# A change to a kernel

A Trainium2 kernel in Tile for eight cores. Each change is traced through the code before it is run; then its result is given, and at the end why.

## The inputs

From the reference program:

~~~python
D_MODEL = 1024
BATCH = 1
SEQ = 128
DEPTH = 1
DEC_BATCH = 1
DEC_SEQ = 1024
PAST_LEN = 128
GRID_W = 64
CHUNK = 128
D_G = 1024
G_HEADS = 8
G_DIM = D_G // G_HEADS
D_RNN = 1024
LRU_HEADS = 16
LRU_DIM = D_RNN // LRU_HEADS
CONV_W = 4
CONV_PAD_L = 2
LRU_C = 8.0
D_FF = 4 * D_MODEL
N_MOD = 6
EPS = 1e-6
SPLITS = [D_G, 2 * D_G, 2 * D_G + D_RNN, 2 * D_G + 2 * D_RNN, 2 * D_G + 2 * D_RNN + D_MODEL]
IN_COLS = 2 * D_G + 2 * D_RNN + 2 * D_MODEL
kernel_name = "hybrid_gmlp_rglru_diffusion_step"
_drawn_inputs = setup_float32
def setup_float32(seed: int = 0) -> dict:
    key = jax.random.key(0)
    ks = jax.random.split(key, 32)
    nrm = lambda k, s, sc: jax.random.normal(k, s, jnp.float32) * sc
    p_lam = jax.random.uniform(ks[20], (DEPTH, 2, D_RNN), jnp.float32, 0.9, 0.999)
    return {
        'x_prompt': nrm(ks[0], (BATCH, SEQ, D_MODEL), 1.0),
        'x_sample': nrm(ks[1], (DEC_BATCH, DEC_SEQ, D_MODEL), 1.0),
        'state_lru': nrm(ks[2], (DEC_BATCH, DEPTH, 2, D_RNN), 0.5),
        'c': nrm(ks[3], (DEC_BATCH, D_MODEL), 1.0),
        'c_ctx': nrm(ks[4], (D_MODEL,), 1.0),
        'w_ada': nrm(ks[5], (DEPTH, D_MODEL, N_MOD * D_MODEL), 0.5 * D_MODEL ** -0.5),
        'b_ada': nrm(ks[6], (DEPTH, N_MOD * D_MODEL), 0.01),
        'g_pre_mix': 1.0 + nrm(ks[7], (DEPTH, D_MODEL), 0.05),
        'g_post_mix': 1.0 + nrm(ks[8], (DEPTH, D_MODEL), 0.05),
        'g_pre_mlp': 1.0 + nrm(ks[9], (DEPTH, D_MODEL), 0.05),
        'g_post_mlp': 1.0 + nrm(ks[10], (DEPTH, D_MODEL), 0.05),
        'w_in': nrm(ks[11], (DEPTH, D_MODEL, IN_COLS), D_MODEL ** -0.5),
        'g_sgu': 1.0 + nrm(ks[12], (DEPTH, D_G), 0.05),
        'w_sp': nrm(ks[13], (DEPTH, G_HEADS, CHUNK, CHUNK), CHUNK ** -0.5),
        'b_sp': 1.0 + nrm(ks[14], (DEPTH, G_HEADS, CHUNK), 0.05),
        'conv_w': nrm(ks[15], (DEPTH, CONV_W, D_RNN), CONV_W ** -0.5),
        'conv_b': nrm(ks[16], (DEPTH, D_RNN), 0.01),
        'w_ra': nrm(ks[17], (DEPTH, 2, LRU_HEADS, LRU_DIM, LRU_DIM), LRU_DIM ** -0.5),
        'b_ra': nrm(ks[18], (DEPTH, 2, D_RNN), 0.1),
        'w_ri': nrm(ks[19], (DEPTH, 2, LRU_HEADS, LRU_DIM, LRU_DIM), LRU_DIM ** -0.5),
        'b_ri': nrm(ks[21], (DEPTH, 2, D_RNN), 0.1),
        'lam': jnp.log(p_lam) - jnp.log1p(-p_lam),
        'w_br_g': nrm(ks[22], (DEPTH, D_G, D_MODEL), D_G ** -0.5),
        'w_br_r': nrm(ks[23], (DEPTH, D_RNN, D_MODEL), D_RNN ** -0.5),
        'w_out': nrm(ks[24], (DEPTH, D_MODEL, D_MODEL), D_MODEL ** -0.5),
        'w_ff1': nrm(ks[25], (DEPTH, D_MODEL, D_FF), D_MODEL ** -0.5),
        'w_ff2': nrm(ks[26], (DEPTH, D_FF, D_MODEL), D_FF ** -0.5),
    }
def setup_float32(seed=0):
    import zlib
    import numpy as np
    out = dict(_drawn_inputs(seed))
    spreads = {}
    factors = {'state_lru': 7.429,
     'g_post_mix': 4.33,
     'g_pre_mlp': 3.628,
     'g_post_mlp': 4.108,
     'g_sgu': 7.947,
     'b_sp': 8.0,
     'b_ra': 2.868}
    for name, (base, spread) in spreads.items():
        noise = np.random.default_rng([zlib.crc32(name.encode()), seed]).standard_normal(out[name].shape)
        drawn = base * np.exp(spread * noise) if base else spread * noise
        out[name] = __import__('jax').numpy.asarray(drawn.astype(out[name].dtype))
    for name, factor in factors.items():
        out[name] = (out[name] * factor).astype(out[name].dtype)
    return out
def setup_inputs():
    return {k: jnp.asarray(v).astype(jnp.bfloat16) for k, v in setup_float32(0).items()}
~~~

## The kernel

This version passes the check below. Parts that the changes do not touch are left out, as marked.

~~~python
from contextlib import ExitStack
from concourse import mybir, bass
from concourse.libnrt import PhysicalAddress, get_dma_mask_from_physical, logical_to_physical_core_id
from concourse.masks import make_identity
BF = mybir.dt.bfloat16
F32 = mybir.dt.float32
AF = mybir.ActivationFunctionType
OP = mybir.AluOpType
ET = mybir.EngineType
AX = ("core_a", "core_b", "hbm")
EPS = 1e-6
def input_shard_spec():
    return {
        "x_prompt": (None, AX, None),
        "x_sample": (None, AX, None),
        "c": (None, AX),
        "c_ctx": (AX,),
        "w_ada": (None, AX, None),
        "state_lru": (None, None, None, AX),
        "g_sgu": (None, AX),
        "w_sp": (None, AX, None, None),
        "b_sp": (None, AX, None),
# ... lines 23 to 32 left out
def kernel(tc, ins, outs):
    nc = tc.nc
    P = 128
    NO = 144
    NH = (64, 80)
    HL = ((0, 64), (64, 144))
    FL = ((0, 96), (96, 144))
    SYNC = mybir.DependencyInfo(mybir.DependencyClass.Sync, mybir.DependencyReason.DATA)
    xp, xsamp = ins["x_prompt"][0], ins["x_sample"][0]
    out_p, out_s, out_st = outs[0][0], outs[1][0], outs[2][0, 0]
    with ExitStack() as es:
# ... lines 44 to 46 left out
        def zbank(dt=F32, name="zb"):
            return ps.tile([P, 512 if dt == F32 else 1024], dt, name=name, tag="z", bufs=6)
        def sbank(shape, dt=F32, name="sbk"):
            return ps.tile(shape, dt, name=name, tag="s", bufs=2)
        xh = big.tile([P, 4, 8, 256], BF, name="xh", tag="xt")
        xhpr = cst.tile([P, 8, P], BF, name="xhpr")
        ss_all = cst.tile([P, 8, 9], F32, name="ss_all")
        ag_all = [cst.tile([P, 8, NO], BF, name=f"ag_all{j}") for j in range(2)]
        yg_all = cst.tile([P, 8, NO], BF, name="yg_all")
        yr_all = cst.tile([P, 8, NO], BF, name="yr_all")
        h2p = [cst.tile([P, 8, n], BF, name=f"h2p{i}") for i, n in enumerate(NH)]
        fr = [cst.tile([P, 8, hi - lo], BF, name=f"fr{i}") for i, (lo, hi) in enumerate(FL)]
        st_all = cst.tile([2, 8, P], BF, name="st_all")
        tok_all = cst.tile([P, 8, 1], F32, name="tok_all")
        wbr2 = [big.tile([P, 8, 1024], BF, name=f"wb{i}") for i in range(2)]
# ... lines 62 to 64 left out
        cc = es.enter_context(tc.collective(
            replica_groups=[list(range(8))], sems=23,
            shared_outs=[t[:] for t in (xh, xhpr, ss_all, *ag_all, yg_all, yr_all, *h2p, *fr, st_all, tok_all,
                                        *wbr2)]))
        sems = list(cc.sems)
        es.enter_context(tc.manual_schedule(engines={ET.PE, ET.Activation, ET.DVE, ET.Pool, ET.SP}))
        def allgather(dst, src, sem, pat="R p f -> S p R f"):
            inc = cc.remote_dma_broadcast_einops(dst[:], src[:], remote_sem=sem, repeat=pat)
            cc.wait_inc(sem, inc, acquire=[dst[:]])
        def alltoall(dst, src, sem, pat="R p S f -> S p R f"):
            inc = cc.remote_dma_broadcast_einops(dst[:], src[:], remote_sem=sem, rearrange=pat)
            cc.wait_inc(sem, inc, acquire=[dst[:]])
        def arms():
            for arm in tc.SwitchCoreId([ET.Pool], n=128):
                me = arm.logical % 8
                def target(r):
                    pd = logical_to_physical_core_id(arm.logical - me + r, arm.node_id_4 & 1, trn_type="TRN2")
                    pa = PhysicalAddress.from_phys(pd)
                    return dict(pid=pa.pnc, routing_id=pa.rid, dma_engine_mask=get_dma_mask_from_physical(arm.pa.phys, pd))
                yield me, target
        def to_partner(dst, src, sem, **kw):
            for me, target in arms():
                cc.remote_dma(dst[:], src, remote_sem=sem, **kw, **target(me ^ 1))
            cc.wait_inc(sem, 16, acquire=[dst[:]])
        chain = []
        def bigload(out, in_, depth=3, after=None):
            d = nc.sync.dma_start(out=out, in_=in_)
            if len(chain) >= depth:
                tc.add_manual_dep(d.ins, chain[-depth].ins.name, SYNC, reason="load depth")
            if after is not None:
                tc.add_manual_dep(d.ins, after.ins.name, SYNC, reason="leave the queues to the exchange")
            chain.append(d)
        U, V, XR, GR, GA, GB = range(6)
        rvb = cst.tile([56, P], BF, name="rvb")
        rv2 = cst.tile([12, P], BF, name="rv2")
        cvb = cst.tile([P, 1], BF, name="cvb")
        rv3 = cst.tile([24, P], BF, name="rv3", tag="rvb")
        cT = cst.tile([P, 2], BF, name="cT")
        wada = ins["w_ada"][0]
        ada1 = [big.tile([P, 1024], BF, name=f"ada1{m}", tag=f"w{6 + m}") for m in range(2)]
        xo_row = big.tile([P, 1024], BF, name="xo_row", tag="th2")
        xo_pr = big.tile([P, P], BF, name="xo_pr", tag="th3")
        epst = cst.tile([P, 1], F32, name="epst")
        nc.vector.memset(epst[:], EPS)
        warm = cst.tile([P, 1], F32, name="warm")
        nc.scalar.activation(warm[:], epst[:], AF.Tanh)
        with nc.allow_non_contiguous_dma("one value per partition"):
            nc.scalar.dma_start(out=cT[:, 0:1], in_=ins["c"].rearrange("o p -> p o"))
            nc.sync.dma_start(out=xo_row[:], in_=xsamp)
            nc.scalar.dma_start(out=cT[:, 1:2], in_=ins["c_ctx"].rearrange("(p o) -> p o", o=1))
        nc.scalar.dma_start(out=xo_pr[:], in_=xp.rearrange("r (k p) -> (r k) p", p=P))
        nc.sync.dma_start(out=ada1[0][:], in_=wada[:, 0:1024])
        wsrc = ins["w_in"][0].rearrange("(k p) n -> p k n", p=P)
        win = [big.tile([P, 8, P], BF, name=f"win{m}", tag=f"w{m}") for m in range(6)]
        def load_w(m, after=None):
            bigload(win[m][:], wsrc[:, :, bass.ds(pid * 128 + m * 1024, 128)], after=after)
        nc.sync.dma_start(out=ada1[1][:], in_=wada[:, 1024:2048])
        pid = nc.sync.partition_id()
        load_w(XR)
        nc.sync.dma_start(out=rvb[0:48, :], in_=ins["b_ada"][0].rearrange("(k p) -> k p", p=P))
        nc.sync.dma_start(out=rvb[48:56, :], in_=ins["g_pre_mix"][0].rearrange("(k p) -> k p", p=P))
        nc.sync.dma_start(out=rv2[0:4, :], in_=ins["conv_w"][0])
        ada2 = big.tile([P, 4096], BF, name="ada2", tag="ada2")
        def load_br(t, nm):
            src = ins[nm][0].rearrange("(k p) n -> p k n", p=P)
            for h in range(4):
                bigload(t[:, 2 * h:2 * h + 2], src[:, 2 * h:2 * h + 2])
        def late_loads(after):
            load_w(V, after)
            with nc.allow_non_contiguous_dma("one value per partition"):
                nc.sync.dma_start(out=cvb[:], in_=ins["conv_b"].rearrange("o p -> p o"))
            for gi, nm in enumerate(("w_ra", "w_ri")):
                for h in range(2):
                    nc.sync.dma_start(out=wblk[64 * h:64 * h + 64, 2 * gi:2 * gi + 2, 64 * h:64 * h + 64],
                                      in_=ins[nm][0, :, h].rearrange("d i j -> i d j"))
            load_w(U)
            load_w(GA)
            for h in range(2):
                bigload(ada2[:, 2048 * h:2048 * h + 2048], wada[:, 2048 + 2048 * h:4096 + 2048 * h])
            load_w(GR)
            load_w(GB)
            for j, nm in enumerate(("g_post_mix", "g_pre_mlp", "g_post_mlp")):
                nc.sync.dma_start(out=rv3[8 * j:8 * j + 8, :], in_=ins[nm][0].rearrange("(k p) -> k p", p=P))
            load_br(wbg, "w_br_g")
        ident = cst.tile([P, P], BF, name="ident")
        make_identity(nc, ident[:])
        ones = cst.tile([P, P], BF, name="ones")
        nc.vector.memset(ones[:], 1.0)
        mhalf = cst.tile([P, 16], F32, name="mhalf")
        nc.vector.memset(mhalf[:], -0.5)
        quart = cst.tile([P, 1], F32, name="quart")
        nc.vector.memset(quart[:], 0.25)
        wblk = cst.tile([P, 4, P], BF, name="wblk")
        nc.vector.memset(wblk[:], 0.0)
        rowt = cst.tile([P, 256], BF, name="rowt")
        nc.vector.memset(rowt[:], 0.0)
        xrb = big.tile([P, 1158], BF, name="xrb", tag="xrb")
        nc.vector.memset(xrb[:, 0:2], 0.0)
        nc.vector.memset(xrb[:, 1026:1029], 0.0)
        nc.vector.memset(xrb[:, 1157:1158], 0.0)
        blk = big.tile([P, P], F32, name="blk", tag="L3")
        nc.gpsimd.memset(blk[:], 1.0)
        for sg, base in ((1, 0), (-1, 7)):
            nc.gpsimd.affine_select(out=blk[:], in_=blk[:], compare_op=OP.is_ge, fill=0.0, base=base,
                                    pattern=[[-8 * sg, 16], [0, 8]], channel_multiplier=sg)
        nc.gpsimd.dma_start(out=rv2[8:10, :], in_=ins["state_lru"][0, 0])
        nc.gpsimd.dma_start(out=rv2[10:12, :], in_=ins["lam"][0])
        thc = cst.tile([P, 2], F32, name="thc")
        tch = cst.tile([P, 2], F32, name="tch")
        scT = cst.tile([P, 2], BF, name="scT")
        ssx = cst.tile([P, 2], F32, name="ssx")
        sxp = cst.tile([P, 2], F32, name="sxp")
        rsx = cst.tile([P, 2], F32, name="rsx")
        junk = big.tile([P, 1024], BF, name="junk", tag="L5")
        xhr = big.tile([P, 1024], BF, name="xhr", tag="L0")
        xhp = big.tile([P, P], BF, name="xhp", tag="L1")
        nc.vector.scalar_tensor_tensor(junk[:, 0:512], xo_row[:, 0:512], 1.0 / 1024, xo_row[:, 0:512], OP.mult, OP.mult, accum_out=ssx[:, 0:1])
        nc.scalar.activation(junk[:, 512:1024], xo_row[:, 512:1024], AF.Square, scale=1.0 / 32, accum_out=ssx[:, 1:2])
        nc.scalar.activation(thc[:], cT[:], AF.Tanh, scale=0.5)
        nc.scalar.dma_start(out=rv2[4:6, :], in_=ins["b_ra"][0])
# ... lines 185 to 192 left out
        v1 = cst.tile([P, 56], F32, name="v1")
        cs = cst.tile([P, 2], F32, name="cs")
        ncs = cst.tile([P, 2], F32, name="ncs")
        def modpart(w, n, dst):
            for t in range(n):
                nc.tensor.matmul(dst[:, 2 * t:2 * t + 2], lhsT=w(t), rhs=scT[:], start=True, stop=True, skip_group_check=True)
        def keep_warm(n):
            wps = zbank()
            for _ in range(n):
                nc.tensor.matmul(wps[:, 0:P], lhsT=ident[:], rhs=ones[:], start=True, stop=True)
        xhs = big.tile([P, 4, 256], BF, name="xhs", tag="L2")
        xhps = big.tile([P, P], BF, name="xhps", tag="gu")
        xo = big.tile([P, 8, NO], BF, name="xo")
        def rows_T(rows, dst, after, between={}):
            tps = []
            for j in range(4):
                tps.append(zbank(BF))
                for kk in range(2):
                    nc.tensor.transpose(tps[j][:, 128 * kk:128 * kk + 128], rows[:, 256 * j + 128 * kk:256 * j + 128 * kk + 128], ident[:])
                if j in between:
                    between[j]()
            for j in range(4):
                d = (nc.scalar.copy if j >= 2 else nc.vector.tensor_copy)(
                    dst(j), tps[j][:, 0:256].rearrange("p (k t) -> p k t", t=128))
                after(j, d)
        def prompt_T(pr):
            tpp = zbank(BF)[:, 0:P]
            nc.tensor.transpose(tpp, pr[:], ident[:])
            return tpp.rearrange("p (r k) -> p k r", k=8)
        pm1 = zbank()
        m1p = cst.tile([P, 32], F32, name="m1p", tag="mp")
        def early_mod(h):
            for t in range(8 * h, 8 * h + 8):
                nc.tensor.matmul(pm1[:, 2 * t:2 * t + 2], lhsT=ada1[h][:, 128 * (t - 8 * h):128 * (t - 8 * h) + 128], rhs=scT[:],
                                 start=True, stop=True, skip_group_check=True)
        def send_piece(j, d):
            if j == 0:
                nc.vector.tensor_copy(m1p[:], pm1[:, 0:32])
                allgather(mod1_all, m1p, sems[0])
            allgather(xh[:, j], xhs[:, j], sems[(1, 15, 17, 18)[j]])
            if j == 0:
                nc.vector.scalar_tensor_tensor(junk[:, 0:128], xo_pr[:], 1.0 / 1024, xo_pr[:], OP.mult, OP.mult, accum_out=sxp[:, 0:1])
        early_mod(0)
        rows_T(xhr, lambda j: xhs[:, j].rearrange("p (k t) -> p k t", t=128), send_piece, {0: lambda: early_mod(1), 1: lambda: keep_warm(5)})
        keep_warm(4)
        sps_ = sbank([P, 1], name="sps_")
        nc.tensor.matmul(sps_[:], lhsT=blk[:], rhs=sxp[:, 0:1], start=True, stop=True)
        nc.vector.tensor_scalar(sxp[:, 1:2], sps_[:], EPS, None, OP.add)
        nc.gpsimd.tensor_tensor(rsx[:, 1:2], sxp[:, 1:2], mhalf[:, 0:1], OP.pow)
        tpb = sbank([P, 56], BF, "tpb")
        nc.tensor.transpose(tpb[:], rvb[:], ident[0:56, 0:56])
        nc.vector.tensor_copy(v1[:], tpb[:])
        rows_T(xo_row, lambda j: xo[:, 2 * j:2 * j + 2, 0:128], lambda j, d: None)
        nc.vector.tensor_scalar(xhp[:], xo_pr[:], rsx[:, 1:2], None, OP.mult)
        tpv2 = zbank(BF)[:, 0:12]
        nc.tensor.transpose(tpv2, rv2[:], ident[0:12, 0:12])
        keep_warm(1)
        xhp_T = prompt_T(xhp)
        xop_T = prompt_T(xo_pr)
        keep_warm(4)
        v2 = cst.tile([P, 35], F32, name="v2")
        lamt = cst.tile([P, 2], F32, name="lamt")
        convw, convb = v2[:, 24:28], v2[:, 28:29]
        hS = big.tile([P, 8, 1152], BF, name="hS", tag="hS")
        A1 = cst.tile([P, 8, 2], F32, name="A1")
        m1 = cst.tile([P, 16, 2], F32, name="m1", tag="ms")
        def modsum(dst, src, o):
            nc.vector.tensor_reduce(dst.rearrange("p n c -> p (n c)"), src.rearrange("p r n -> p n r"), mybir.AxisListType.X, OP.add)
            nc.vector.tensor_tensor(dst, dst, v1[:, o:o + dst.shape[1]].unsqueeze(2).broadcast_to(list(dst.shape)), OP.add)
        modsum(m1[:], mod1_all, 0)
        nc.vector.scalar_tensor_tensor(A1[:], m1[:, 8:16], 1.0, v1[:, 48:56].unsqueeze(2).broadcast_to([P, 8, 2]), OP.add, OP.mult)
        def modulate(j):
            for kk in range(2):
                k = 2 * j + kk
                dst, src = hS[:, k, 0:1024].rearrange("p (r t) -> p r t", t=128), xh[:, j, :, 128 * kk:128 * kk + 128]
                if kk and j < 2:
                    nc.scalar.activation(dst, src, AF.Identity, scale=A1[:, k, 0:1], bias=m1[:, k, 0:1])
                else:
                    nc.vector.tensor_scalar(dst, src, A1[:, k, 0:1], m1[:, k, 0:1], OP.mult, OP.add)
        def modulate_prompt(k, eng):
            dst = hS[:, k, 1024:1152].rearrange("p (r t) -> p r t", t=16)
            src = xhpr[:, :, 16 * k:16 * k + 16]
            if eng is nc.scalar:
                nc.scalar.activation(dst, src, AF.Identity, scale=A1[:, k, 1:2], bias=m1[:, k, 1:2])
            else:
                eng.tensor_scalar(dst, src, A1[:, k, 1:2], m1[:, k, 1:2], OP.mult, OP.add)
        PIECES = ((0, 512), (512, 1024), (1024, 1152))
        def zpiece(m, lo, hi):
            zp = zbank()
            for k in range(8):
                nc.tensor.matmul(zp[:, 0:hi - lo], lhsT=win[m][:, k, :], rhs=hS[:, k, lo:hi], start=(k == 0), stop=(k == 7))
            return zp
        W = 1155
        xr_ps = {}
        def xr_mm(j):
            for i, (lo, hi) in enumerate(PIECES[0:2]):
                if j == 0:
                    xr_ps[i] = zbank()
                for k in (2 * j, 2 * j + 1):
                    nc.tensor.matmul(xr_ps[i][:, 0:hi - lo], lhsT=win[XR][:, k, :], rhs=hS[:, k, lo:hi], start=(k == 0), stop=(k == 7))
        def xr_ev(j):
            lo, hi = PIECES[j]
            off = 2 + lo if lo < 1024 else 1029
            (nc.scalar.copy if j == 1 else nc.vector.tensor_copy)(xrb[:, off:off + hi - lo], xr_ps[j][:, 0:hi - lo])
        gv = big.tile([P, 9, P], BF, name="gv", tag="gv")
        gsq = big.tile([P, 9, P], BF, name="gsq", tag="gsq")
        ssv = cst.tile([P, 9], F32, name="ssv")
        v_ps = {}
        def v_mm(c):
            c0 = c // 4 * 4
            if c == c0:
                v_ps[c0] = zbank()
            for k in range(8):
                nc.tensor.matmul(v_ps[c0][:, 128 * (c - c0):128 * (c - c0) + 128], lhsT=hS[:, k, 128 * c:128 * c + 128],
                                 rhs=win[V][:, k, :], start=(k == 0), stop=(k == 7))
        def v_ev(c0, c1):
            nc.scalar.activation(gv[:, c0:c1], v_ps[c0][:, 0:128 * (c1 - c0)].rearrange("p (c f) -> p c f", f=P), AF.Gelu_apprx_tanh)
        dg = cst.tile([P, 4, P], BF, name="dg")
        hb = cst.tile([P, 4], F32, name="hb")
        sp = cst.tile([P, 8], F32, name="sp")
        def small_consts():
            nc.vector.tensor_copy(v2[:, 24:28], tpv2[:, 0:4])
            nc.vector.tensor_copy(v2[:, 29:35], tpv2[:, 4:10])
            nc.vector.tensor_copy(lamt[:], tpv2[:, 10:12])
            lam = lamt[:]
            nc.vector.tensor_scalar(sp[:, 0:2], lam, -1.0, None, OP.mult)
            nc.vector.tensor_tensor(sp[:, 2:4], lam, sp[:, 0:2], OP.min)
            nc.vector.tensor_scalar(hb[:], v2[:, 29:33], 0.5, None, OP.mult)
        def softplus():
            nc.scalar.activation(sp[:, 4:6], sp[:, 2:4], AF.Exp)
            nc.scalar.activation(sp[:, 6:8], sp[:, 4:6], AF.Ln, bias=1.0)
            nc.scalar.activation(warm[:], epst[:], AF.Gelu_apprx_tanh)
        def decay_consts():
            nc.vector.tensor_copy(v2[:, 28:29], cvb[:])
            nc.vector.scalar_tensor_tensor(cs[:], sp[:, 0:2], 0.0, sp[:, 6:8], OP.max, OP.add)
            nc.vector.tensor_scalar(ncs[:], cs[:], -4.0, None, OP.mult)
            nc.vector.tensor_scalar(cs[:], cs[:], -8.0, None, OP.mult)
        xsq = big.tile([P, 8, NH[0]], BF, name="xsq", tag="L4")
        s1 = big.tile([P, NH[0]], F32, name="s1", tag="rl")
        wsp = cst.tile([P, P], BF, name="wsp", tag="wsp")
        d = nc.vector.tensor_copy(xhps[:].rearrange("p (k t) -> p k t", t=16), xhp_T)
        allgather(xhpr, xhps, sems[21])
        late_loads(d)
        for j in range(4):
            modulate(j)
            xr_mm(j)
            if j == 0:
                small_consts()
                nc.vector.tensor_copy(xo[:, :, 128:144], xop_T)
                keep_warm(4)
                for k in range(4):
                    nc.gpsimd.tensor_scalar(dg[:, k], ident[:], convw[:, k:k + 1], None, OP.mult)
                nc.gpsimd.dma_start(out=wsp[:], in_=ins["w_sp"][0, 0])
                nc.gpsimd.dma_start(out=rowt[0:1, 0:128], in_=ins["b_sp"][0])
                nc.gpsimd.dma_start(out=rowt[0:1, 128:256], in_=ins["g_sgu"][:, :])
            if j == 1:
                softplus()
            if j == 3:
                for i in range(2):
                    xr_ev(i)
                decay_consts()
        xc = big.tile([P, W], BF, name="xc", tag="xc")
        GP = ((0, 511), (511, 1023), (1023, W))
        def conv(j):
            lo, hi = GP[j]
            zp = zbank()
            for k in range(4):
                nc.tensor.matmul(zp[:, 0:hi - lo], lhsT=dg[:, k], rhs=xrb[:, lo + k:hi + k], start=(k == 0), stop=(k == 3))
            if j == 1:
                nc.scalar.activation(xc[:, lo:hi], zp[:, 0:hi - lo], AF.Identity, bias=convb)
            else:
                nc.vector.tensor_scalar(xc[:, lo:hi], zp[:, 0:hi - lo], convb, None, OP.add)
        th = [big.tile([P, W], F32, name=f"th{g}", tag=f"L{2 + g}") for g in range(2)]
        th += [big.tile([P, W], BF, name=f"th{g}", tag=f"th{g}") for g in (2, 3)]
        def gate(g, j):
            lo, hi = GP[j]
            gp = zbank()
            nc.tensor.matmul(gp[:, 0:hi - lo], lhsT=wblk[:, g, :], rhs=xc[:, lo:hi], start=True, stop=True)
            nc.scalar.activation(th[g][:, lo:hi], gp[:, 0:hi - lo], AF.Tanh, bias=hb[:, g:g + 1], scale=0.5)
        v_mm(0)
        conv(0)
        conv(1)
        v_mm(1)
        for k in range(8):
            modulate_prompt(k, nc.vector if k % 2 else nc.gpsimd)
        gate(0, 0)
        gate(1, 0)
        v_mm(2)
        gate(2, 0)
        gate(3, 0)
        xr_ps[2] = zpiece(XR, 1024, 1152)
        xr_ev(2)
        v_mm(3)
        gate(0, 1)
        gate(1, 1)
        v_mm(8)
        conv(2)
        v_ev(8, 9)
        nc.scalar.activation(xsq[:], xo[:, :, 0:NH[0]], AF.Square)
        nc.gpsimd.tensor_tensor(xsq[:, 0:4], xsq[:, 0:4], xsq[:, 4:8], OP.add)
        v_mm(4)
        v_mm(5)
        gate(2, 1)
        gate(3, 1)
        v_ev(0, 4)
        v_mm(6)
        tpw = sbank([P, P], BF, "tpw")
        nc.tensor.transpose(tpw[:], wsp[:], ident[:])
        wspT = cst.tile([P, P], BF, name="wspT")
        nc.vector.tensor_copy(wspT[:], tpw[:])
        gps = sbank([P, P], name="gps")
        nc.tensor.matmul(gps[:], lhsT=ones[:], rhs=rowt[:, 128:256], start=True, stop=True)
        gbc = cst.tile([P, P], BF, name="gbc", tag="wsp")
        nc.vector.tensor_copy(gbc[:], gps[:])
        v_mm(7)
        for g in range(4):
            gate(g, 2)
        v_ev(4, 8)
        s1_ps = sbank([P, NH[0]], name="s1_ps")
        for k in range(4):
            nc.tensor.matmul(s1_ps[:], lhsT=ones[:], rhs=xsq[:, k], start=(k == 0), stop=(k == 3))
        nc.vector.tensor_copy(s1[:], s1_ps[:])
        pm2 = sbank([P, 64], name="pm2")
        modpart(lambda t: ada2[:, 128 * t:128 * t + 128], 32, pm2)
        m2p = cst.tile([P, 64], F32, name="m2p", tag="mp")
        nc.vector.tensor_tensor(gsq[:], gv[:], gv[:], OP.mult)
        nc.vector.tensor_reduce(ssv[:], gsq[:], mybir.AxisListType.X, OP.add)
        allgather(ss_all, ssv, sems[2])
        vn = big.tile([P, 9, P], BF, name="vn", tag="vn")
# ... lines 422 to 424 left out
        for d in range(2):
            nc.vector.scalar_tensor_tensor(th[2 + d][:], th[2 + d][:], 1.0, xc[:], OP.add, OP.mult)
        av = [big.tile([P, W], F32, name=f"av{d}", tag=f"L{d}") for d in range(2)]
        ty = [big.tile([P, W], F32, name=f"ty{d}", tag=f"L{4 + d}") for d in range(2)]
        ag = [big.tile([P, 8, NO], BF, name=f"ag{j}", tag=f"ag{j}") for j in range(2)]
        yg = big.tile([P, 8, NO], BF, name="yg", tag="yg")
        yr = big.tile([P, 8, NO], BF, name="yr", tag="yr")
        gu = big.tile([P, 1152], BF, name="gu", tag="gu")
        def slots(t, lo, hi):
            return t[:, lo // 128:hi // 128, 0:128] if lo < 1024 else t[:, :, 128:144]
        def pview(ap, lo):
            return ap.rearrange("p (s t) -> p s t", t=128 if lo < 1024 else 16)
        for d in range(2):
            nc.scalar.activation(ty[d][:], th[d][:], AF.Exp, bias=cs[:, d:d + 1], scale=cs[:, d:d + 1])
        for d in range(2):
            nc.scalar.activation(av[d][:], th[d][:], AF.Exp, bias=ncs[:, d:d + 1], scale=ncs[:, d:d + 1])
        sq = big.tile([P, 2, W], BF, name="sq", tag="xt")
        for d in range(2):
            nc.scalar.activation(sq[:, d], ty[d][:], AF.Sqrt, scale=-0.25, bias=quart[:])
        u_ps = []
        def raw_u(idx):
            lo, hi = PIECES[idx]
            zp = zpiece(U, lo, hi)
            u_ps.append((lo, hi, zp))
        raw_u(0)
        raw_u(1)
        raw_u(2)
        ga_ps = [zpiece(GA, lo, hi) for lo, hi in PIECES]
        rv = cst.tile([P, 9], F32, name="rv")
# ... lines 454 to 458 left out
        nc.vector.tensor_scalar(v1[:, 32:40], v1[:, 32:40], 1.0, None, OP.add)
        for lo, hi, zp in u_ps:
            nc.vector.tensor_copy(gu[:, lo:hi], zp[:, 0:hi - lo])
        for c in range(9):
            nc.vector.tensor_scalar(vn[:, c], vn[:, c], rv[:, c:c + 1], None, OP.mult)
        M4 = big.tile([P, 4, 64], F32, name="M4", tag="ggr")
        M2 = cst.tile([P, 32, 2], F32, name="M2", tag="ms")
# ... lines 466 to 470 left out
        wout = [big.tile([P, 1024], BF, name=f"wout{k}", tag=f"w{k}") for k in worder[:4]]
# ... lines 472 to 474 left out
        ff1 = big.tile([P, 8, 2048], BF, name="ff1")
# ... lines 476 to 478 left out
        def spatial(idx):
            lo, hi = PIECES[idx]
            c0, c1 = lo // 128, hi // 128
            n = c1 - c0
            zp = zbank()
            nc.tensor.matmul(zp[:, 0:128 * n], lhsT=ones[:], rhs=rowt[:, 0:128].unsqueeze(1).broadcast_to([P, n, P]), start=True, stop=False,
                             skip_group_check=True)
            for c in range(c0, c1):
                nc.tensor.matmul(zp[:, 128 * (c - c0):128 * (c - c0) + 128], lhsT=vn[:, c], rhs=wspT[:], start=False, stop=(c == c1 - 1),
                                 skip_group_check=True)
            return zp
        hv = [big.tile([P, W], BF, name=f"hv{d}", tag=f"L{2 + d}") for d in range(2)]
        def scan(d, part=None):
            a, b, h, h0 = av[d], ty[d], hv[d], v2[:, 33 + d:34 + d]
            if d == 0:
                nc.vector.tensor_tensor_scan(h[:, 0:1024], a[:, 0:1024], b[:, 0:1024], h0, OP.mult, OP.add)
                nc.vector.tensor_tensor_scan(h[:, 1027:W], a[:, 1027:W], b[:, 1027:W], 0.0, OP.mult, OP.add)
            elif part == 0:
                nc.vector.tensor_tensor_scan(h[:, 1023:511:-1], a[:, 1023:511:-1], b[:, 1023:511:-1], h0, OP.mult, OP.add)
                nc.vector.tensor_copy(hmid[:], h[:, 512:513])
            else:
                nc.vector.tensor_tensor_scan(h[:, 511::-1], a[:, 511::-1], b[:, 511::-1], hmid[:], OP.mult, OP.add)
                nc.vector.tensor_tensor_scan(h[:, W - 1:1026:-1], a[:, W - 1:1026:-1], b[:, W - 1:1026:-1], 0.0, OP.mult, OP.add)
        hmid = cst.tile([P, 1], F32, name="hmid")
        def drive(d):
            return nc.vector.scalar_tensor_tensor(ty[d][:], sq[:, d], 0.5e-6, th[2 + d][:], OP.max, OP.mult)
        drive(0)
        nc.vector.tensor_scalar(v2[:, 0:8], tpv3[:, 0:8], 0.5, None, OP.mult)
        nc.vector.tensor_copy(v2[:, 8:24], tpv3[:, 8:24])
        coef = cst.tile([P, 3, 8, 2], F32, name="coef")
        def vecb(o):
            return v2[:, o:o + 8].unsqueeze(2).broadcast_to([P, 8, 2])
        for q, o, g in ((0, 0, 0), (1, 16, 8), (2, 24, 16)):
            nc.gpsimd.tensor_tensor(coef[:, q], M2[:, o:o + 8], vecb(g), OP.mult)
        ggr = big.tile([P, 1152], BF, name="ggr", tag="ggr")
        scan(0)
        nc.scalar.activation(gu[:], gu[:], AF.Gelu_apprx_tanh)
        for idx, (lo, hi) in enumerate(PIECES):
            nc.scalar.activation(slots(ag[0], lo, hi), pview(ga_ps[idx][:, 0:hi - lo], lo), AF.Tanh, scale=0.5)
        alltoall(ag_all[0], ag[0], sems[4])
        for lo, hi in PIECES:
            zp = zpiece(GR, lo, hi)
            nc.scalar.activation(ggr[:, lo:hi], zp[:, 0:hi - lo], AF.Gelu_apprx_tanh)
        sps = [spatial(idx) for idx in range(3)]
        drive1 = drive(1)
# ... lines 524 to 529 left out
        for lo, hi in PIECES:
            zp = zpiece(GB, lo, hi)
            nc.scalar.activation(slots(ag[1], lo, hi), pview(zp[:, 0:hi - lo], lo), AF.Tanh, scale=0.5)
        nc.scalar.activation(warm[:], epst[:], AF.Sqrt)
        st2 = cst.tile([P, 2], BF, name="st2")
# ... lines 535 to 542 left out
        wout += [big.tile([P, 1024], BF, name=f"wout{k}", tag=f"w{k}") for k in worder[4:]]
        ff2 = [big.tile([P, 8, 1024], BF, name=f"ff2{h}", tag=("xt", "hS")[h]) for h in range(2)]
        src2 = ins["w_ff2"][0].rearrange("(k p) n -> p k n", p=P)
        for k in range(4, 7):
            bigload(wout[k][:], srco[:, k])
        bigload(wout[7][:], srco[:, 7], after=drive1)
        bigload(ff1[:, 1], src1[:, 1])
        for k in range(2, 8):
            bigload(ff1[:, k], src1[:, k], after=yr_op)
        for h in range(8):
            bigload(ff2[h // 4][:, 2 * (h % 4):2 * (h % 4) + 2], src2[:, 2 * h:2 * h + 2])
        cx = [big.tile([P, 8, NO], dt, name=f"cx{q}", tag=tg) for q, (dt, tg) in
              enumerate(((BF, "L4"), (BF, "L5"), (BF, "ag0"), (BF, "xc")))]
        csrc = (coef[:, 0], M2[:, 8:16], coef[:, 1], coef[:, 2])
        for q in (0, 2, 1, 3):
            nc.gpsimd.tensor_copy(cx[q][:, :, 0:128], csrc[q][:, :, 0:1].broadcast_to([P, 8, 128]))
            nc.gpsimd.tensor_copy(cx[q][:, :, 128:144], csrc[q][:, :, 1:2].broadcast_to([P, 8, 16]))
        def full(dt, name, tag):
            return big.tile([P, 8, NO], dt, name=name, tag=tag)
        TB1, TB2 = full(BF, "tb1", "L0"), full(BF, "tb2", "L1")
        X1, TT = full(BF, "x1", "L2"), full(BF, "t", "L3")
        MGT, SQ = full(BF, "mg", "gu"), full(BF, "sq", "gv")
        H2 = [big.tile([P, 8, n], BF, name=f"h2{i}", tag=("vn", "gsq")[i]) for i, n in enumerate(NH)]
        def stage(lhs, rhs, nk, n, m0, m1):
            zp = zbank()
            for m in range(m0, m1):
                for k in range(nk):
                    nc.tensor.matmul(zp[:, (m - m0) * n:(m - m0 + 1) * n], lhsT=lhs(k, m), rhs=rhs(k), start=(k == 0), stop=(k == nk - 1))
            return zp[:, 0:(m1 - m0) * n].rearrange("p (m t) -> p m t", t=n)
        def cols(w):
            return lambda k, m: w[:, k, 128 * m:128 * m + 128]
        MG = (((0, 4), (4, 8)), ((0, 4), (4, 8)))
        def branch_mm(w, src, i, m0, m1):
            lo, hi = HL[i]
            return stage(cols(w), lambda k: src[:, k, lo:hi], 8, hi - lo, m0, m1)
        def branch_ev(t, j, i, m0, m1, zv, eng=nc.vector):
            lo, hi = HL[i]
            nc.vector.scalar_tensor_tensor(t[:, m0:m1, lo:hi], ag_all[j][:, m0:m1, lo:hi], 1.0, zv, OP.add, OP.mult)
            if j:
                eng.tensor_tensor(MGT[:, m0:m1, lo:hi], TB1[:, m0:m1, lo:hi], TB2[:, m0:m1, lo:hi], OP.add)
        def branch_g(i, m0, m1):
            branch_ev(TB1, 0, i, m0, m1, branch_mm(wbg, yg_all, i, m0, m1))
        def branch_r(i, m0, m1):
            branch_ev(TB2, 1, i, m0, m1, branch_mm(wbr, yr_all, i, m0, m1))
        def ssum(lo, hi):
            sps = sbank([P, hi - lo], name="ssps")
            for m in range(8):
                nc.tensor.matmul(sps[:], lhsT=ones[:], rhs=SQ[:, m, lo:hi], start=(m == 0), stop=(m == 7))
            return sps
        def row_sd(sps, tag):
            sd = cst.tile([P, sps.shape[1]], F32, name=f"sd{tag}", tag="sd")
            nc.scalar.activation(sd[:], sps[:], AF.Sqrt, scale=1.0 / 1024, bias=epst[:])
            return sd
        def row_r(sd, tag):
            n = sd.shape[1]
            r = cst.tile([P, n], BF, name=f"rst{tag}", tag="rst", bufs=2)
            with nc.allow_low_precision("row scale, as the activations it scales"):
                nc.vector.reciprocal(r[:], sd[:])
            return r[:].unsqueeze(1).broadcast_to([P, 8, n])
        def rstd(sps, tag):
            return row_r(row_sd(sps, tag), tag)
        zo = {}
        def out_mm(i, g, k0, k1):
            (lo, hi), (m0, m1) = HL[i], MG[i][g]
            n = hi - lo
            if k0 == 0:
                zo[i, g] = zbank()
            for m in range(m0, m1):
                for k in range(k0, k1):
                    nc.tensor.matmul(zo[i, g][:, (m - m0) * n:(m - m0 + 1) * n], lhsT=wout[k][:, 128 * m:128 * m + 128], rhs=MGT[:, k, lo:hi],
                                     start=(m == m0 and k == 0), stop=(k == 7), skip_group_check=True)
            if k1 == 8:
                zo[i, g] = zo[i, g][:, 0:(m1 - m0) * n].rearrange("p (m t) -> p m t", t=n)
                nc.scalar.activation(SQ[:, m0:m1, lo:hi], zo[i, g], AF.Square, scale=0.5)
        def outproj(i, g):
            out_mm(i, g, 0, 8)
        def out_ev(i, g):
            (lo, hi), (m0, m1) = HL[i], MG[i][g]
            nc.vector.tensor_tensor(TT[:, m0:m1, lo:hi], zo[i, g], cx[0][:, m0:m1, lo:hi], OP.mult)
        def worder_k(k):
            return k
        def mid1(i, sps):
            lo, hi = HL[i]
            r = rstd(sps, f"a{i}")
            nc.vector.tensor_tensor(TT[:, :, lo:hi], TT[:, :, lo:hi], r, OP.mult)
            nc.vector.tensor_tensor(X1[:, :, lo:hi], TT[:, :, lo:hi], xo[:, :, lo:hi], OP.add)
            nc.scalar.activation(SQ[:, :, lo:hi], X1[:, :, lo:hi], AF.Square)
            nc.vector.tensor_tensor(TT[:, :, lo:hi], X1[:, :, lo:hi], cx[2][:, :, lo:hi], OP.mult)
        def mid2(i, sps):
            lo, hi = HL[i]
            r = rstd(sps, f"b{i}")
            nc.vector.tensor_tensor(TT[:, :, lo:hi], TT[:, :, lo:hi], r, OP.mult)
            nc.vector.tensor_tensor(H2[i][:], TT[:, :, lo:hi], cx[1][:, :, lo:hi], OP.add)
            to_partner(h2p[i], H2[i][:], sems[7 + i])
        ft2 = big.tile([P, 2, 16, NO], BF, name="ft2", tag="ada2")
        fto, ftp = ft2[:, 0], ft2[:, 1]
        nrl = [0]
        def ff1_group(ft, src, i, m0, m1, between=None):
            lo, hi = HL[i]
            n = hi - lo
            if between is None:
                zv = stage(cols(ff1), lambda k: src[:, k], 8, n, m0, m1)
            else:
                zp = zbank()
                for k0 in (0, 4):
                    for m in range(m0, m1):
                        for k in range(k0, k0 + 4):
                            nc.tensor.matmul(zp[:, (m - m0) * n:(m - m0 + 1) * n], lhsT=ff1[:, k, 128 * m:128 * m + 128], rhs=src[:, k],
                                             start=(m == m0 and k == 0), stop=(k == 7), skip_group_check=True)
                    if k0 == 0:
                        between()
                zv = zp[:, 0:(m1 - m0) * n].rearrange("p (m t) -> p m t", t=n)
            nrl[0] += 1
            rl = big.tile([P, m1 - m0, n], BF, name=f"rl{n}", tag=("rl", "xrb")[nrl[0] % 2])
# ... lines 657 to 681 left out
        s23 = sbank([P, 2, n0], name="s23")
        for q, src in enumerate((XT, T2)):
            for m in range(8):
                nc.tensor.matmul(s23[:, q], lhsT=ones[:], rhs=src[:, m], start=(m == 0), stop=(m == 7))
        zr1 = branch_mm(wbr, yr_all, 1, 4, 8)
        qA = cst.tile([P, n0], F32, name="qA")
# ... lines 688 to 707 left out
        tok = cst.tile([P, 1], F32, name="tok")
# ... lines 709 to 718 left out
        x1row = big.tile([P, 2, 1024], BF, name="x1row", tag="L1")
# ... lines 720 to 730 left out
        strow = cst.tile([2, P], BF, name="strow")
# ... lines 732 to 736 left out
        yrow = [big.tile([96, 1024], BF, name="yrow0", tag="th2"), big.tile([128, 512], BF, name="yrow1", tag="th3")]
# ... lines 738 to 740 left out
        fs = [big.tile([P, 8, hi - lo], BF, name=f"fs{i}", tag=("yg", "vn")[i]) for i, (lo, hi) in enumerate(FL)]
        def ff2_mm(ft, j, m0, m1, between={}):
            lo, hi = FL[j]
            n = hi - lo
            zp = zbank()
            for m in range(m0, m1):
                if m in between:
                    between[m]()
                for k in range(16):
                    nc.tensor.matmul(zp[:, (m - m0) * n:(m - m0 + 1) * n], lhsT=ff2[k // 8][:, k % 8, 128 * m:128 * m + 128], rhs=ft[:, k, lo:hi],
                                     start=(m == m0 and k == 0), stop=(k == 15), skip_group_check=True)
            return zp[:, 0:(m1 - m0) * n].rearrange("p (m t) -> p m t", t=n)
        def partner_mm(j, m0, m1, sem):
            nc.scalar.copy(fs[j][:, m0:m1], ff2_mm(ftp, j, m0, m1))
            if sem is not None:
                s0 = 0
                to_partner(fr[j][:, s0:m1], fs[j][:, s0:m1], sem, **(dict(local_sem=sems[20]) if j else {}))
        own_z = {}
        def own_mm(j, m0, m1, between={}):
            own_z[j, m0] = ff2_mm(fto, j, m0, m1, between)
        def own_ev(j, m0, m1):
            lo, hi = FL[j]
            zv = own_z[j, m0]
            if j == 0:
                zs = TB1[:, m0:m1, lo:hi]
                nc.vector.tensor_tensor(zs, zv, fr[j][:, m0:m1], OP.add)
                zv = zs
            else:
                nc.tensor.matmul(zv, lhsT=ident[:], rhs=fr[j][:, m0:m1], start=False, stop=True, skip_group_check=True)
            nc.scalar.activation(SQ[:, m0:m1, lo:hi], zv, AF.Square)
            nc.vector.tensor_tensor(GB2[:, m0:m1, lo:hi], zv, cx[3][:, m0:m1, lo:hi], OP.mult)
        def own_pe(j, ps2, m0, m1):
            lo, hi = (FL[0], (80, 144))[j]
            n = hi - lo
            sps, tp = ps2
            for o in ((0,), (0, 64))[j]:
                for m in range(m0, m1):
                    nc.tensor.matmul(sps[o:o + n, :], lhsT=SQ[:, m, lo:hi], rhs=ones[:, 0:1], start=(m == 0), stop=(m == 7),
                                     skip_group_check=True)
            for k in range(m0, m1):
                o, c = (0, k) if j == 0 else (64 * (k // 4), k % 4)
                nc.tensor.transpose(tp[o:o + n, 128 * c:128 * c + 128], GB2[:, k, lo:hi], ident[:])
        def send_rows(parts, last=None):
            for me, target in arms():
                for dst, src, sem in parts:
                    if me:
                        cc.remote_dma(dst[:, me], src, remote_sem=sem, local_sem=sems[20], **target(0))
                    else:
                        inc = sum(target(r)["dma_engine_mask"].bit_count() for r in range(1, 8))
                        cc.wait_inc(sem, inc, acquire=[dst])
                if last is not None:
                    n = target(me ^ 1)["dma_engine_mask"].bit_count() + (target(0)["dma_engine_mask"].bit_count() * 4 if me else 0)
                    cc.wait_inc(sems[20], n, acquire_for_writing=last, block_collective=True)
        def own_rows(j, ps2):
            sps, tp = ps2
            np_ = (96, 128)[j]
            r = cst.tile([P, 1], F32, name=f"rr{j}")
            nc.scalar.activation(r[0:np_, :], sps[0:np_, :], AF.Sqrt, scale=1.0 / 1024, bias=epst[0:np_, :])
            nc.vector.reciprocal(r[0:np_, :], r[0:np_, :])
            for h in range((2, 1)[j]):
                c = slice(512 * h, 512 * h + 512)
                nc.vector.scalar_tensor_tensor(yrow[j][:, c], tp[0:np_, c], r[0:np_, :], x1row[0:np_, j, c], OP.mult, OP.add)
        def give_rows(j):
            if j == 0:
                send_rows([(rows_in[0][h], yrow[0][:, 512 * h:512 * h + 512], sems[(13, 16)[h]]) for h in range(2)])
            else:
                send_rows([(rows_in[1][o], yrow[1][64 * o + 16:64 * o + 64], sems[(14, 19)[o]]) for o in range(2)],
                          [fs[1][:], yrow[0][:], yrow[1][:]])
        rows_in = [[wbr2[0][0:96, :, 512 * h:512 * h + 512] for h in range(2)],
                   [wbr2[1][64 * h + 16:64 * h + 64, :, 512 * h:512 * h + 512] for h in range(2)]]
        OS = out_s.rearrange("(r t) d -> t r d", t=128)
        OPR = out_p.rearrange("(r t) d -> t r d", t=16)
# ... lines 813 to 848 left out
~~~

## The check

Each version is built for the chip and then run in the instruction-level simulator with its race detector on. The run must end, and the outputs must be finite and agree with the reference within bounds. A version can fail by a data race, a semaphore race, a deadlock, NaN or inf, wrong values, a read of memory that it has not written, or a refusal by the build. The simulator fills memory that was never written with NaN and refuses most reads of bytes that still belong to an earlier tile. Tile gives a tile its slot at its first write; tiles of one tag take their slots in the order in which the code first writes them, while other ready work may be reordered; a deadlock over slots is found when the kernel is built.

## Change 1, to the kernel above

~~~diff
--- before.py
+++ after.py
@@ -130,13 +130,13 @@
             for h in range(4):
                 bigload(t[:, 2 * h:2 * h + 2], src[:, 2 * h:2 * h + 2])
         def late_loads(after):
-            load_w(V, after)
             with nc.allow_non_contiguous_dma("one value per partition"):
                 nc.sync.dma_start(out=cvb[:], in_=ins["conv_b"].rearrange("o p -> p o"))
             for gi, nm in enumerate(("w_ra", "w_ri")):
                 for h in range(2):
                     nc.sync.dma_start(out=wblk[64 * h:64 * h + 64, 2 * gi:2 * gi + 2, 64 * h:64 * h + 64],
                                       in_=ins[nm][0, :, h].rearrange("d i j -> i d j"))
+            load_w(V, after)
             load_w(U)
             load_w(GA)
             for h in range(2):
@@ -262,10 +262,11 @@
         modsum(m1[:], mod1_all, 0)
         nc.vector.scalar_tensor_tensor(A1[:], m1[:, 8:16], 1.0, v1[:, 48:56].unsqueeze(2).broadcast_to([P, 8, 2]), OP.add, OP.mult)
         def modulate(j):
-            for kk in range(2):
+            for h, kk in ((0, 0), (0, 1), (1, 0), (1, 1)):
                 k = 2 * j + kk
-                dst, src = hS[:, k, 0:1024].rearrange("p (r t) -> p r t", t=128), xh[:, j, :, 128 * kk:128 * kk + 128]
-                if kk and j < 2:
+                dst = hS[:, k, 512 * h:512 * h + 512].rearrange("p (r t) -> p r t", t=128)
+                src = xh[:, j, 4 * h:4 * h + 4, 128 * kk:128 * kk + 128]
+                if h and kk:
                     nc.scalar.activation(dst, src, AF.Identity, scale=A1[:, k, 0:1], bias=m1[:, k, 0:1])
                 else:
                     nc.vector.tensor_scalar(dst, src, A1[:, k, 0:1], m1[:, k, 0:1], OP.mult, OP.add)
@@ -311,7 +312,6 @@
         hb = cst.tile([P, 4], F32, name="hb")
         sp = cst.tile([P, 8], F32, name="sp")
         def small_consts():
-            nc.vector.tensor_copy(v2[:, 24:28], tpv2[:, 0:4])
             nc.vector.tensor_copy(v2[:, 29:35], tpv2[:, 4:10])
             nc.vector.tensor_copy(lamt[:], tpv2[:, 10:12])
             lam = lamt[:]
@@ -323,7 +323,6 @@
             nc.scalar.activation(sp[:, 6:8], sp[:, 4:6], AF.Ln, bias=1.0)
             nc.scalar.activation(warm[:], epst[:], AF.Gelu_apprx_tanh)
         def decay_consts():
-            nc.vector.tensor_copy(v2[:, 28:29], cvb[:])
             nc.vector.scalar_tensor_tensor(cs[:], sp[:, 0:2], 0.0, sp[:, 6:8], OP.max, OP.add)
             nc.vector.tensor_scalar(ncs[:], cs[:], -4.0, None, OP.mult)
             nc.vector.tensor_scalar(cs[:], cs[:], -8.0, None, OP.mult)
@@ -336,21 +335,21 @@
         for j in range(4):
             modulate(j)
             xr_mm(j)
-            if j == 0:
+            if j == 2:
                 small_consts()
                 nc.vector.tensor_copy(xo[:, :, 128:144], xop_T)
-                keep_warm(4)
+            if j == 0:
+                nc.vector.tensor_copy(v2[:, 24:28], tpv2[:, 0:4])
                 for k in range(4):
                     nc.gpsimd.tensor_scalar(dg[:, k], ident[:], convw[:, k:k + 1], None, OP.mult)
                 nc.gpsimd.dma_start(out=wsp[:], in_=ins["w_sp"][0, 0])
                 nc.gpsimd.dma_start(out=rowt[0:1, 0:128], in_=ins["b_sp"][0])
                 nc.gpsimd.dma_start(out=rowt[0:1, 128:256], in_=ins["g_sgu"][:, :])
-            if j == 1:
-                softplus()
             if j == 3:
                 for i in range(2):
                     xr_ev(i)
-                decay_consts()
+                nc.vector.tensor_copy(v2[:, 28:29], cvb[:])
+                softplus()
         xc = big.tile([P, W], BF, name="xc", tag="xc")
         GP = ((0, 511), (511, 1023), (1023, W))
         def conv(j):
@@ -358,10 +357,7 @@
             zp = zbank()
             for k in range(4):
                 nc.tensor.matmul(zp[:, 0:hi - lo], lhsT=dg[:, k], rhs=xrb[:, lo + k:hi + k], start=(k == 0), stop=(k == 3))
-            if j == 1:
-                nc.scalar.activation(xc[:, lo:hi], zp[:, 0:hi - lo], AF.Identity, bias=convb)
-            else:
-                nc.vector.tensor_scalar(xc[:, lo:hi], zp[:, 0:hi - lo], convb, None, OP.add)
+            nc.vector.tensor_scalar(xc[:, lo:hi], zp[:, 0:hi - lo], convb, None, OP.add)
         th = [big.tile([P, W], F32, name=f"th{g}", tag=f"L{2 + g}") for g in range(2)]
         th += [big.tile([P, W], BF, name=f"th{g}", tag=f"th{g}") for g in (2, 3)]
         def gate(g, j):
@@ -369,9 +365,10 @@
             gp = zbank()
             nc.tensor.matmul(gp[:, 0:hi - lo], lhsT=wblk[:, g, :], rhs=xc[:, lo:hi], start=True, stop=True)
             nc.scalar.activation(th[g][:, lo:hi], gp[:, 0:hi - lo], AF.Tanh, bias=hb[:, g:g + 1], scale=0.5)
-        v_mm(0)
         conv(0)
         conv(1)
+        decay_consts()
+        v_mm(0)
         v_mm(1)
         for k in range(8):
             modulate_prompt(k, nc.vector if k % 2 else nc.gpsimd)
~~~

### Trace

1. Hunks in the diff's order.
 - `late_loads`: `load_w(V, after)` moves behind the `cvb` load and the four `wblk` loads. SP queue; tiles `win[V]`, `cvb`, `wblk`; list `chain`.
 - `modulate`: four half-width steps over `(h, kk)` instead of two; `hS`, `xh`, DVE and ACT.
 - `small_consts` and `decay_consts`: each loses one copy into `v2` (columns 24:28 and 28:29).
 - j loop: `small_consts` and the `xo` copy go from j == 0 to j == 2; `keep_warm(4)` goes (one tile of tag "z"); the 24:28 copy stays at j == 0; the 28:29 copy and `softplus` sit at j == 3.
 - `conv`: the ACT eviction for j == 1 becomes a DVE one.
 - `decay_consts` now follows `conv(1)`, and `v_mm(0)` follows both convs.

2. SP order. Before, the V load's wait on `d` held back everything behind it; now `cvb` and `wblk` can start sooner. Does `wblk` still see its zeros? `nc.vector.memset(wblk[:], 0.0)` is written earlier, and Tile's write-after-write tracking makes the DMAs wait for it. `cvb` has no earlier writer. `chain` gets entries only from `bigload`, so its order is still XR, V, U, GA and so on, with the same depth-3 edges. V still waits on `d`, the DVE copy into `xhps`, which needs only `xhp_T` from PE. Nothing on SP is needed by that transpose beyond loads already issued above. No cycle arises.

3. Shapes and coverage of `modulate`. For h=0, `hS[:, k, 0:512]` splits into r=4, t=128; `xh[:, j, 0:4, 128*kk:...]` is [P, 4, 128], since `xh` is [P, 4, 8, 256]. For h=1 it is columns 512:1024 and rows 4:8. First trip j=0: k=0 then 1 for columns 0:512, then both for 512:1024. Middle j=2: k=4, 5. Last j=3: k=6, 7, upper bound row 8 and column 1024. All 16 halves are written once, with scalars `A1[:, k, 0:1]` and `m1[:, k, 0:1]` of the right k.

4. Can ACT read `xh[:, 2]` or `xh[:, 3]` before arrival, since it formerly read only j < 2? `cc.wait_inc(sem, inc, acquire=[dst[:]])` names `xh[:, j]` as acquired, and the ACT read comes later in the code on those bytes, so Tile orders it. DVE and ACT write disjoint columns of `hS`. The later tile `sq` of tag "xt" waits for all readers of `xh`, ACT included. `xr_mm(j)` reads `hS[:, k, 512:1024]` after both writers by tracked dependencies.

5. Who writes `v2` before each read? At j == 0, `nc.vector.tensor_copy(v2[:, 24:28], tpv2[:, 0:4])` precedes `dg`, whose scalar is `convw` = 24:28. At j == 2, 29:35 is written and then `hb` from 29:33; the first reader is `gate(0, 0)`, after the loop. At j == 3, 28:29 is copied from `cvb`, and the first reader is `conv(0)`'s eviction. `h0`, columns 33 and 34, is read in `scan`, far later.

6. The `sp` chain: j == 2 writes `sp[:, 0:2]` and `sp[:, 2:4]`; `softplus` at j == 3 reads 2:4 and writes 4:6 and 6:8; `decay_consts` reads 0:2 and 6:8. `lamt` is written in `small_consts` before its own use. Outside `decay_consts`, `cs` and `ncs` are first read at the `AF.Exp` calls for `ty` and `av`, after the gates. No read is orphaned by the move.

7. Slots of tag "z", 6. `tpv2` and `xop_T` now live until j == 2. At `xr_mm(0)`, if `xhp_T` has been freed by the `xhps` copy, the live set is `tpv2`, `xop_T`, `xr_ps[0]`, `xr_ps[1]`: 4. Counting `xhp_T` and the preceding warm tile as still unreleased gives 6, still enough. No "z" tile is requested in j = 1..3.

8. Suppose the allocator made a tile take the slot of the sixth before it; would `xr_ps[1]` then hang on `tpv2`? Its release needs DVE to reach `small_consts` at j == 2. DVE gets there through `modulate(0..2)`, which wait on remote pieces and not on `xr_mm`. So PE would only stall. The capacity count in step 7 makes even that unnecessary.

9. Tail of the order: `conv(0)`, `conv(1)`, `v_mm(0)`. With `xr_ps[0:2]` perhaps unreleased that is 5 tiles. From `v_mm(1)` on, the sequence is unchanged, with `v_ps[0]` held until `v_ev(0, 4)`; `v_ps[8]` and `v_ps[4]` join it later, as the gates come and go. An ACT-evicted gate frees itself without needing `v_ev`.

10. Cross-engine cycle at the new spot? DVE order: `xr_ev(0)`, copy of `cvb`, conv(0) and conv(1) evictions, `decay_consts`. ACT order: `modulate(3)` part, `xr_ev(1)`, `softplus`, later `gate`. PE: `xr_mm(3)`, `conv(0)`, `conv(1)`, `v_mm(0)`. `decay_consts` waits for `softplus`, which waits for `small_consts` on DVE, already past. `conv(1)` waits for `xr_ev(1)`, which waits for `xr_mm(3)`. `gate(0, 0)` needs `xc` and `hb`. Every arrow points back in program order.

11. Conv inputs. `conv(0)` reads `xrb` 0..513: the memset gives 0:2 and `xr_ev(0)` gives 2:514. `conv(1)` reads 511..1025; `xr_ev(1)` gives 514:1026. Both are complete before PE starts, through tracked reads. `conv(2)` stays behind `xr_ev(2)`.

12. Legality of the DVE eviction for j == 1: one PSUM tensor input of 512 fp32, a [P, 1] fp32 scalar in SBUF, output bf16 at element 511 of `xc`. The Trainium skill's VectorE and PSUM pages allow a PSUM read with one tensor input, and its SBUF page wants only element alignment; 1022 bytes is a multiple of 2. The arithmetic is the same add in fp32, so values hold.

13. `xo[:, :, 128:144]` is now copied at j == 2. `xsq` reads only `xo[:, :, 0:64]`; the first printed reader of 128:144 is `mid1(1, ...)`, well behind. The removed `keep_warm` feeds nothing, and no wait went with it. The left-out lines 62 to 64 and 185 to 192 presumably concern `rv2` and `mod1_all`; neither is altered here.

14. Weighing: no race, unwritten read, slot cycle or illegal operand was found. The riskiest new access is ACT's read of `xh[:, 2]` and `xh[:, 3]`, closed by `acquire=[dst[:]]`; next is the longer life of `tpv2` and `xop_T`, closed by the count of at most 6. The expected result is a pass, with residual doubt about the unseen lines.

Verdict before the run: it passes the check (chance of passing: 93 in 100).

### Result

The version passed the check.

## Why change 1 passed

A near version read memory that it had not written, or went out of bounds:

~~~text
concourse.bass_interp.WorkerFailure: Worker process crashed during simulation: 1 (exit code 1), 2 (exit code 1), 3 (exit code 1), 4 (exit code 1), 8 (exit code 1)
Worker 1 raised RuntimeError: Attempt to read data for sbuf tensor v2_301 (id: 63) accessed memory that's uninitialized
(The other workers' errors are in this exception's `raised`, and on stderr.)
~~~

From that version to this one:

~~~diff
--- before.py
+++ after.py
@@ -313,5 +313,4 @@
         sp = cst.tile([P, 8], F32, name="sp")
         def small_consts():
-            nc.vector.tensor_copy(v2[:, 24:28], tpv2[:, 0:4])
             nc.vector.tensor_copy(v2[:, 29:35], tpv2[:, 4:10])
             nc.vector.tensor_copy(lamt[:], tpv2[:, 10:12])
@@ -341,4 +340,5 @@
                 nc.vector.tensor_copy(xo[:, :, 128:144], xop_T)
             if j == 0:
+                nc.vector.tensor_copy(v2[:, 24:28], tpv2[:, 0:4])
                 for k in range(4):
                     nc.gpsimd.tensor_scalar(dg[:, k], ident[:], convw[:, k:k + 1], None, OP.mult)
~~~

The change could most easily have broken at `convw`, which is `v2[:, 24:28]`. `small_consts()` used to fill those columns and ran at `j == 0`, just before the Pool loop that builds `dg`. The change postpones that call to `j == 2`, while the loop `nc.gpsimd.tensor_scalar(dg[:, k], ident[:], convw[:, k:k + 1], None, OP.mult)` stays at `j == 0`.

One line keeps it right: `nc.vector.tensor_copy(v2[:, 24:28], tpv2[:, 0:4])`, taken out of `small_consts` and put at `j == 0` directly above that loop. The write therefore precedes the read in the code, and Tile's dependency tracking makes Pool wait for DVE.

The near version differs only in that line's place: it left the copy in `small_consts`, so the read came two trips before the write. Here Tile's dependency tracking could point the read only to a write above it in the code, so the read had nothing to wait for. The simulator stopped with `Attempt to read data for sbuf tensor v2_301` as uninitialized. The message names the tensor, not the reader; but the two versions differ only in where this copy stands, and the `dg` multiply is the only reader of 24:28 between the two places, so it is the read that failed.

The rest of the postponed call is read late enough. `hb` and `sp[:, 2:4]` are written at `j == 2`; `softplus()` reads `sp[:, 2:4]` at `j == 3`, and `gate(0, 0)` reads `hb` after the loop.

On a chip. No chip run of this version is shown, and a pass in the simulator leaves that open.

The trace in hindsight. The forecast was right. Step 5 decided it: it paired the copy of `v2[:, 24:28]` at `j == 0` with `dg`'s scalar `convw`, the exact pair that the near version had in the wrong order. Step 6 did the same for the `sp` chain.



Step 13's "presumably concern `rv2` and `mod1_all`" is a guess about left-out lines, and the verdict did not need it. The pass settles, for this build and simulation, the doubt over the longer life of `tpv2` and `xop_T` in steps 7 and 8: no slot deadlock was found. The trace ranked the ACT reads of `xh[:, 2]` and `xh[:, 3]` as riskiest; the near version shows that the postponed call of `small_consts` was the place that had actually failed.

To carry over. When a helper that fills several column ranges of one tile is called later, list the readers of each range and check that every reader left at the old place still has its write above it in the code.
